# A change to a kernel

A Trainium2 kernel in raw Bass. Each change is traced through the code before it is run; then its result is given, and at the end why.

## The inputs

From the reference program:

~~~python
D_MODEL = 2048
BATCH = 1
SEQ = 256
DEPTH = 2
N_MIXERS = 2
NORM_EPS = 1e-6
ATT_HEADS = 16
ATT_HEAD_DIM = D_MODEL // ATT_HEADS
ATT_WIDTH = ATT_HEADS * ATT_HEAD_DIM
MOBA_BLOCK = 256
MOBA_TOPK = 3
MOBA_QCHUNK = 16
ROPE_THETA = 10000.0
MLSTM_HEADS = 8
MLSTM_V_WIDTH = 2 * D_MODEL
MLSTM_V_DIM = MLSTM_V_WIDTH // MLSTM_HEADS
MLSTM_QK_DIM = MLSTM_V_DIM // 2
MLSTM_QK_WIDTH = MLSTM_HEADS * MLSTM_QK_DIM
MLSTM_CONV = 4
MLSTM_CHUNK = 64
MLSTM_IN_WIDTH = 2 * MLSTM_QK_WIDTH + 3 * MLSTM_V_WIDTH + 2 * MLSTM_HEADS
kernel_name = "hybrid_moba_mlstm_adaln"
_drawn_inputs = setup_inputs
def setup_inputs(seed: int = 0) -> dict:
    key = jax.random.key(seed)
    ks = jax.random.split(key, 16)
    d = D_MODEL
    n_att = (DEPTH + 1) // 2
    n_ml = DEPTH // 2
    nrm = jax.random.normal
    x = nrm(ks[0], (BATCH, SEQ, d), jnp.float32)
    c = nrm(ks[1], (BATCH, d), jnp.float32)
    norm_w = 1.0 + 0.02 * nrm(ks[2], (DEPTH, d), jnp.float32)
    ada_w = nrm(ks[3], (DEPTH, d, 3 * d), jnp.float32) * d ** -0.5
    ada_b = 0.02 * nrm(ks[4], (DEPTH, 3 * d), jnp.float32)
    att_w_in = nrm(ks[5], (n_att, d, 4 * ATT_WIDTH), jnp.float32) * d ** -0.5
    att_q_norm = 1.0 + 0.02 * nrm(ks[6], (n_att, ATT_HEAD_DIM), jnp.float32)
    att_k_norm = 1.0 + 0.02 * nrm(ks[7], (n_att, ATT_HEAD_DIM), jnp.float32)
    att_w_out = nrm(ks[8], (n_att, ATT_WIDTH, d), jnp.float32) * ATT_WIDTH ** -0.5
    mlstm_w_in = nrm(ks[9], (n_ml, d, MLSTM_IN_WIDTH), jnp.float32) * d ** -0.5
    i_bias = 0.1 * nrm(ks[10], (n_ml, MLSTM_HEADS), jnp.float32)
    f_bias = 3.0 + 3.0 * jax.random.uniform(ks[11], (n_ml, MLSTM_HEADS), jnp.float32)
    mlstm_gate_b = jnp.concatenate([i_bias, f_bias], axis=-1)
    mlstm_conv_w = nrm(ks[12], (n_ml, MLSTM_CONV, 2 * MLSTM_QK_WIDTH), jnp.float32) * MLSTM_CONV ** -0.5
    mlstm_norm_w = 1.0 + 0.02 * nrm(ks[13], (n_ml, MLSTM_V_WIDTH), jnp.float32)
    mlstm_w_out = nrm(ks[14], (n_ml, MLSTM_V_WIDTH, d), jnp.float32) * MLSTM_V_WIDTH ** -0.5
    return {"x": x, "c": c, "norm_w": norm_w, "ada_w": ada_w, "ada_b": ada_b,
            "att_w_in": att_w_in, "att_q_norm": att_q_norm, "att_k_norm": att_k_norm,
            "att_w_out": att_w_out, "mlstm_w_in": mlstm_w_in, "mlstm_gate_b": mlstm_gate_b,
            "mlstm_conv_w": mlstm_conv_w, "mlstm_norm_w": mlstm_norm_w, "mlstm_w_out": mlstm_w_out}
def setup_inputs(seed=0):
    import zlib
    import numpy as np
    out = dict(_drawn_inputs(seed))
    spreads = {}
    factors = {'norm_w': 6.063, 'att_q_norm': 8.0, 'att_k_norm': 8.0, 'mlstm_norm_w': 8.0}
    for name, (base, spread) in spreads.items():
        noise = np.random.default_rng([zlib.crc32(name.encode()), seed]).standard_normal(out[name].shape)
        drawn = base * np.exp(spread * noise) if base else spread * noise
        out[name] = __import__('jax').numpy.asarray(drawn.astype(out[name].dtype))
    for name, factor in factors.items():
        out[name] = (out[name] * factor).astype(out[name].dtype)
    return out
~~~

## The kernel

This version passes the check below. Parts that the changes do not touch are left out, as marked.

~~~python
from contextlib import ExitStack
import concourse.bass as bass
from concourse import mybir
ALU = mybir.AluOpType
ACT = mybir.ActivationFunctionType
AX = mybir.AxisListType
F32 = mybir.dt.float32
F32R = mybir.dt.float32r
BF16 = mybir.dt.bfloat16
P = 128
D = 2048
SEQ = 256
NT = SEQ // P
KT = D // P
# ... lines 15 to 26 left out
KG = 2
UNIT = KT // KG
BODY = 5 * UNIT
HEAD = 4 * UNIT
LEAD = 5
NG0 = HEAD + (G0 - 1) * BODY + UNIT
NG = NG0 + HEAD + (H1 - 1) * BODY + UNIT
ADA_SLOTS = 4
CHUNKS = D // NC
C_ID, C_TRI, C_MASK, C_COS, C_SIN = 0, P, 3 * P, 4 * P, 4 * P + NT * HD
C_ALL = 4 * P + 2 * NT * HD
def build(nc, x, c, norm_w, ada_w, ada_b, att_w_in, att_q_norm, att_k_norm, att_w_out,
# ... lines 39 to 48 left out
    with ctx:
# ... lines 50 to 147 left out
        shift_flat = shift_c[:].rearrange("p l t -> p (l t)")
        conv_flat = conv_c[:].rearrange("p j k -> p (j k)")
        neg_m_flat = neg_m[:].rearrange("p t h -> p (t h)")
        floor_flat = floor_m[:]
        BC_BANK = (0, 1, 3)
        proj = [[ctx.enter_context(nc.psum_tensor(f"proj{a}{t}", [P, NC], F32)) for t in range(NT)]
                for a in range(2)]
        mix = [ctx.enter_context(nc.psum_tensor(f"mix{i}", [P, NC], F32)) for i in range(4)]
        def sem(name):
            return ctx.enter_context(nc.semaphore(name))
        consts_in, rows_in, norms_in, gates_in = (sem(n) for n in (
            "consts_in", "rows_in", "norms_in", "gates_in"))
        x_in, x_again, ones_set, rows_turned = (sem(n) for n in (
            "x_in", "x_again", "ones_set", "rows_turned"))
        cond_ready, rows_out, masks_ready, rope_table = (sem(n) for n in (
            "cond_ready", "rows_out", "masks_ready", "rope_table"))
        pad_zeroed, half_set, hi_ready, lo_ready = (sem(n) for n in (
            "pad_zeroed", "half_set", "hi_ready", "lo_ready"))
        granule_used, ada_tile, ada_bias_in, ada_summed = (sem(n) for n in (
            "granule_used", "ada_tile", "ada_bias_in", "ada_summed"))
        gate_out, mod_out, bias_zeroed, in_evac = (sem(n) for n in (
            "gate_out", "mod_out", "bias_zeroed", "in_evac"))
        out_part, out_evac, xsq_ready, xss_ready = (sem(n) for n in (
            "out_part", "out_evac", "xsq_ready", "xss_ready"))
        xrs_step, xn_act, xn_dve, ht_done = (sem(n) for n in (
            "xrs_step", "xn_act", "xn_dve", "ht_done"))
        h_act, h_ready, rope_part, rope_done = (sem(n) for n in (
            "h_act", "h_ready", "rope_part", "rope_done"))
        qk_rs_step, qkt_done, qkT_ready, s0_done = (sem(n) for n in (
            "qk_rs_step", "qkt_done", "qkT_ready", "s0_done"))
        max_step, p0_ready, inv0_ready, pt0_done = (sem(n) for n in (
            "max_step", "p0_ready", "inv0_ready", "pt0_done"))
        pT0_ready, pv0_done, y_done, yt_done = (sem(n) for n in (
            "pT0_ready", "pv0_done", "y_done", "yt_done"))
        y_hi_ready, y_lo_ready, gate_hi_ready, gate_lo_ready = (sem(n) for n in (
            "y_hi_ready", "y_lo_ready", "gate_hi_ready", "gate_lo_ready"))
        gates_done, g_step, g_act, cum_done = (sem(n) for n in (
            "gates_done", "g_step", "g_act", "cum_done"))
        row_step, bc_done, bc_ready, m_done = (sem(n) for n in (
            "row_step", "bc_done", "bc_ready", "m_done"))
        neg_m_ready, floor_ready, conv_step, qk1_ready = (sem(n) for n in (
            "neg_m_ready", "floor_ready", "conv_step", "qk1_ready"))
        s1_done, d1_ready, p1_ready, den_step = (sem(n) for n in (
            "s1_done", "d1_ready", "p1_ready", "den_step"))
        pt1_done, pT1_ready, pv1_done, sq1_ready = (sem(n) for n in (
            "pt1_done", "pT1_ready", "pv1_done", "sq1_ready"))
        coef_step, y_part, x1_step, x1_chunk = (sem(n) for n in (
            "coef_step", "y_part", "x1_step", "x1_chunk"))
        stored, stream_zeroed, gate_summed = (sem(n) for n in (
            "stored", "stream_zeroed", "gate_summed"))
        raw_in = [ctx.enter_context(nc.semaphore(f"raw_in{i}")) for i in range(LEAD)]
        ada_in = [ctx.enter_context(nc.semaphore(f"ada_in{i}")) for i in range(ADA_SLOTS)]
        def wait(eng, sem, value):
            if not isinstance(value, int) or value > 0:
                eng.wait_ge(sem, value)
        def number(it, c):
            return it * BODY + c
        def fills(it, c):
            return it * (BODY // LEAD) + (c // LEAD + 1)
        MOD, GATE = 0, 1
        ADA_LOOP = 4 * KT
        ADA_GATE0 = ADA_LOOP + (G0 - 2) * 2 * KT
        ADA_GATE1 = ADA_GATE0 + 2 * KT
        def ada_at(count, span):
            at = {}
# ... lines 213 to 219 stand in the diff
                return 3, i - MIXED
            block, j = i // 6, i % 6
            return (j // 2, 2 * block + j % 2) if block == 3 else (j % 3, 2 * block + j // 3)
        H_STEPS = (2, 3)
        LO_STEPS = (5, 6, 8, 9, 10, 12)
# ... lines 225 to 231 stand in the diff
            wait(sp, lo_ready, number(it, c) - LEAD + 1)
            sp.dma_start(raw[:, c % LEAD, :].rearrange("p (t n) -> p t n", t=tiles), src
                         ).then_inc(raw_in[c % LEAD], 16)
        def load_in0(sp, g, it, c, i):
            u, t0 = i // UNIT, KG * (i % UNIT)
            load_raw(sp, it, c, w_in0[:, t0:t0 + KG, bass.ds(u * D + g * NC, NC)])
        def load_in1(sp, h, it, c, i):
            u, t0 = i // UNIT, KG * (i % UNIT)
            if u == 0:
                half, t0 = i // 4, 2 * KG * (i % 4)
                load_raw(sp, it, c, w_in1[:, t0:t0 + 2 * KG, bass.ds(h * DK + half * QK1, DK)], 2 * KG)
            else:
                load_raw(sp, it, c, w_in1[:, t0:t0 + KG, bass.ds(2 * QK1 + (u - 1) * VW1 + h * DV, NC)])
        def load_out(sp, w, g, it, c, q):
            t0 = KG * (q % 2)
            load_raw(sp, it, c, w[:, bass.ds(g * 4 + t0, KG), (q // 2) * NC:(q // 2 + 1) * NC])
        def load_ada(sp, layer, kind, b, it, first, a):
            n = first + a
            cols = [slice(0, 2), bass.ds(b * NC, NC)] if kind == MOD else [slice(2, 3), bass.ds(b * 2 * NC, 2 * NC)]
            if a % KT == 0:
                wait(sp, ada_tile, it * (2 * KT) + (n - KT + 1))
                bias = ada_bias[0:1] if kind == MOD else ada_bias[0:1].rearrange("p s n -> p (s n)")
                sp.dma_start(bias, ada_rows[layer:layer + 1, cols[0], cols[1]]).then_inc(ada_bias_in, 16)
            wait(sp, ada_tile, it * (2 * KT) + (n - ADA_SLOTS + 1))
            dst = ada_raw[:, n % ADA_SLOTS]
            if kind == GATE:
                dst = dst.rearrange("p s n -> p (s n)")
            sp.dma_start(dst, ada[layer][:, a % KT, cols[0], cols[1]]).then_inc(ada_in[n % ADA_SLOTS], 16)
        def sp_group0(sp, it, ada_granule, at):
            for i in range(BODY):
                if i < HEAD:
                    load_in0(sp, it + 1, it, HEAD + i, i)
                else:
                    load_out(sp, w_out0, it, it, HEAD + i, i - HEAD)
                for a in at.get(i - LEAD, []):
                    ada_granule(a)
        def sp_group1(sp, it):
            for i in range(BODY):
                if i < HEAD:
                    load_in1(sp, it + 1, it, NG0 + HEAD + i, i)
                else:
                    load_out(sp, w_out1, it, it, NG0 + HEAD + i, i - HEAD)
        def sp_program(sp):
            sp.dma_start(const[:], consts[:, 0:C_COS]).then_inc(consts_in, 16)
            sp.dma_start(rows_c, c[0].rearrange("(t p) -> t p", p=P)).then_inc(rows_in, 16)
            sp.dma_start(rows_n, norm_w.rearrange("l (t p) -> (l t) p", p=P)).then_inc(rows_in, 16)
            sp.dma_start(rows_v, mlstm_norm_w[0].rearrange("(t p) -> t p", p=P)).then_inc(rows_in, 16)
            sp.dma_start(conv_rows, mlstm_conv_w[0]).then_inc(rows_in, 16)
            sp.wait_ge(bias_zeroed, 1)
            def mixed_granule(i):
                u, r = head0(i)
                load_in0(sp, 0, 0, i, u * UNIT + r)
            for b in range(4):
                for a in range(KT):
                    load_ada(sp, 0, MOD, b, 0, b * KT, a)
                    if b == 0 and a == 4:
                        sp.dma_start(stream[:], x_v).then_inc(x_in, 16)
                    for i in mixed_at(b, a + 1):
                        mixed_granule(i)
                if b == 0:
                    sp.dma_start(trig, consts[:, C_COS:C_ALL].rearrange("p (s t d) -> p s t d", s=2, t=NT)
                                 ).then_inc(norms_in, 16)
                    for i, w in enumerate((att_q_norm, att_k_norm)):
                        sp.dma_start(qk_norm[:, i, :], w[0:1, :].to_broadcast([P, HD])).then_inc(norms_in, 16)
            mixed_granule(MIXED - 1)
            for i in range(MIXED, HEAD):
                load_in0(sp, 0, 0, i, i)
            sp.dma_start(gate_b[:], mlstm_gate_b[0:1, :].to_broadcast([P, 2 * H1])).then_inc(gates_in, 16)
            sp.dma_start(gate_w[:], w_in1[:, :, 2 * QK1 + 3 * VW1:]).then_inc(gates_in, 16)
            with sp.Fori(0, G0 - 2) as it:
                sp_group0(sp, it, lambda a: load_ada(sp, 1, MOD, it * 2 + a // KT, it, ADA_LOOP, a), AT_LOOP)
            sp_group0(sp, G0 - 2, lambda a: load_ada(sp, 0, GATE, a // KT, 0, ADA_GATE0, a), AT_GATE0)
            base = HEAD + (G0 - 1) * BODY
            for q in range(UNIT):
                load_out(sp, w_out0, G0 - 1, 0, base + q, q)
            sp.wait_ge(ada_tile, ADA_GATE1)
            for q in range(CHUNKS):
                sp.dma_start(ada_raw[:, q], x_v[:, :, q * NC:(q + 1) * NC]).then_inc(x_again, 16)
            for i in range(HEAD):
                load_in1(sp, 0, 0, NG0 + i, i)
                for a in AT_GATE1.get(i - LEAD, []):
                    if a == 0:
                        sp.wait_ge(x1_chunk, CHUNKS)
                    load_ada(sp, 1, GATE, a // KT, 0, ADA_GATE1, a)
            with sp.Fori(0, H1 - 2) as it:
                sp_group1(sp, it)
            sp_group1(sp, H1 - 2)
            base = NG0 + HEAD + (H1 - 1) * BODY
            for q in range(UNIT):
                load_out(sp, w_out1, H1 - 1, 0, base + q, q)
            for q in range(CHUNKS):
                sp.wait_ge(out_evac, 2 + CHUNKS * (G0 + H1 - 1) + q + 1)
                sp.dma_start(out_v[:, :, q * NC:(q + 1) * NC], stream[:, :, q * NC:(q + 1) * NC]
                             ).then_inc(stored, 16)
            sp.wait_ge(stored, 16 * CHUNKS)
        def hi(act, it, c):
            act.wait_ge(raw_in[c % LEAD], fills(it, c) * 16)
            wait(act, granule_used, number(it, c) - LEAD + 1)
            act.activation(w_hi[:, c % LEAD, :], raw[:, c % LEAD, :], ACT.Copy).then_inc(hi_ready, 1)
        def norm_act(act, layer):
            for q in range(CHUNKS):
                if layer == 0:
                    act.wait_ge(x_in, 16)
                else:
                    act.wait_ge(x1_chunk, q + 1)
                for t in range(NT):
                    act.activation(xn[:, t, q * NC:(q + 1) * NC], stream[:, t, q * NC:(q + 1) * NC],
# ... lines 339 to 344 stand in the diff
            return mix[q % 4] if layer else mix[3 - q % 2]
        def h_make(act, layer, q):
            act.wait_ge(mod_out, q // 2 + 1 if layer == 0 else 2 * CHUNKS)
            act.wait_ge(ht_done, UNIT * layer + q + 1)
            wait(act, h_ready, UNIT * layer + q - 1)
            for k in range(2):
                kt = 2 * q + k
                ps = turn_bank(layer, q)[:, k * SEQ:(k + 1) * SEQ]
                act.activation(h_hi[:, kt, :], ps, ACT.Identity, scale=scale_c[:, layer, kt:kt + 1],
                               bias=shift_c[:, layer, kt:kt + 1])
                act.activation(h_full[:, q % 2, k * SEQ:(k + 1) * SEQ], ps, ACT.Identity,
                               scale=scale_c[:, layer, kt:kt + 1],
                               bias=shift_c[:, layer, kt:kt + 1]).then_inc(h_act, 1)
        def q_evac(act, g, end):
            wait(act, s0_done, g)
            qk_evac(act, g, 0, end)
        def qk_evac(act, g, u, end):
            act.wait_ge(granule_used, end)
            for t in range(NT):
                act.activation(qk_in[:, u, t].rearrange("p h d -> p (h d)"), proj[u % 2][t][:], ACT.Copy)
            wait(act, in_evac, 4 * g + u)
            for t in range(NT):
                for h in range(HG):
                    i = (u * NT + t) * HG + h
                    op = act.activation(dump0[:, t, h], proj[u % 2][t][:, h * HD:(h + 1) * HD],
                                        ACT.Square, accum_out=qk_ss[:, i:i + 1])
            op.then_inc(in_evac, 1)
        def copy_evac(act, u, end, dst, func=ACT.Copy, banks=None):
            act.wait_ge(granule_used, end)
            for t in range(NT):
                op = act.activation(dst[:, t, :], (banks or proj[u % 2])[t][:], func)
            op.then_inc(in_evac, 1)
        def qkT_evac(act, g):
            act.wait_ge(qkt_done, g + 1)
            for h in range(HG):
                op = act.activation(qkT[:, h].rearrange("p s t -> p (s t)"), mix[h][:], ACT.Copy)
            op.then_inc(qkT_ready, 1)
        def exp0(act, g):
            act.wait_ge(max_step, 2 * g + 2)
            for h in range(HG):
                for t in range(NT):
                    a, b = (0, P) if t == 0 else (P, 3 * P)
                    i = t * HG + h
                    op = act.activation(p0[:, h, a:b], mix[h][:, a:b], ACT.Exp, scale=q_scale[:, i:i + 1],
                                        bias=neg_max[:, i:i + 1], accum_out=row_sum[:, i:i + 1])
            op.then_inc(p0_ready, 1)
        def pT0_evac(act, g):
            act.wait_ge(pt0_done, g + 1)
            for h in range(HG):
                op = act.activation(pT0[:, h, :], mix[h][:, 0:3 * P], ACT.Copy)
            op.then_inc(pT0_ready, 1)
        def y_hi_act(act, n, scales=None, y_hi=y_hi):
            act.wait_ge(yt_done, n + 1)
            for f in range(4):
                op = act.activation(y_hi[:, f, :], mix[2 + f // 2][:, (f % 2) * SEQ:(f % 2 + 1) * SEQ], ACT.Copy,
                                    **({} if scales is None else {"scale": vnorm_c[:, bass.ds(scales * 4 + f, 1)]}))
            op.then_inc(y_hi_ready, 1)
        def gate_evac(act, bank, b):
            act.wait_ge(gate_summed, b + 1)
            act.activation(gate[:, (b % CHUNKS) * NC:(b % CHUNKS + 1) * NC], mix[bank][:], ACT.Copy
                           ).then_inc(gate_out, 1)
        def act_group0(act, g, it, base):
            def end(u):
                return number(it, base + UNIT * (u + 1))
            tasks = {7: [lambda: q_evac(act, g, end(0))],
# ... lines 410 to 437 left out
        def squares1(act, h):
            act.wait_ge(pv1_done, h + 1)
            for t in range(NT):
                op = act.activation(y1[:, t, :], mix[2 + t][:], ACT.Square, accum_out=ss1[:, t:t + 1])
            op.then_inc(sq1_ready, 1)
        def bc_evac(act, heads):
            for h in heads:
                act.wait_ge(bc_done, h + 1)
                act.activation(a_bc[:, h, :], mix[BC_BANK[h % 3]][:, 0:3 * P], ACT.Copy).then_inc(bc_ready, 1)
        def act_group1(act, h, it, base):
            def end(u):
                return number(it, base + UNIT * (u + 1))
            return {7: [lambda: conv_in(act, h, end(0))],
                    12: [lambda: silu_qk(act, h)],
                    14: [lambda: decay1(act, h)],
                    15: [lambda: copy_evac(act, 1, end(1), v1)],
                    17: [lambda: pT1_evac(act, h)],
                    19: [lambda: squares1(act, h)],
                    23: [lambda: copy_evac(act, 2, end(2), o1, ACT.Sigmoid)],
                    31: [lambda: copy_evac(act, 3, end(3), z1, ACT.Silu)]}
        def run(eng, prepare, it, base, n, tasks, start=0):
            for i in range(start, n):
                prepare(eng, it, base + i + LEAD)
                for task in tasks.get(i, []):
                    task()
        def merged(*tables):
            out = {}
            for t in tables:
                for i, tasks in t.items():
                    out.setdefault(i, []).extend(tasks)
            return out
        def gate_tasks(fn, places, b0):
            return {p: [lambda j=j, bank=bank: fn(bank, b0 + j)] for j, (p, bank) in enumerate(places)}
        def act_program(act):
            act.wait_ge(consts_in, 16)
            act.activation(mask_b[:], const[:, C_MASK:C_MASK + P], ACT.Copy)
            act.activation(ident_b[:], ident, ACT.Copy).then_inc(masks_ready, 1)
            act.wait_ge(rows_turned, 1)
            act.activation(cond[:], proj[1][0][:, 0:KT], ACT.Silu).then_inc(cond_ready, 1)
            norm_act(act, 0)
            for b in range(4):
                for i in range(5):
                    hi(act, 0, 6 * b + i)
                h_make(act, 0, 2 * b)
                h_make(act, 0, 2 * b + 1)
                hi(act, 0, 6 * b + 5)
            ends = {19: lambda: q_evac(act, 0, 20), 21: lambda: qk_evac(act, 0, 1, 22),
                    23: lambda: copy_evac(act, 2, 24, v0, banks=mix)}
            for i in range(19, MIXED):
                hi(act, 0, i + LEAD)
                if i in ends:
                    ends[i]()
            z_copy = lambda end: copy_evac(act, 3, end, z0.rearrange("p t h d -> p t (h d)"), ACT.Silu)
            run(act, hi, 0, 0, HEAD, {
                25: [lambda: qkT_evac(act, 0)], 27: [lambda: exp0(act, 0)], 30: [lambda: pT0_evac(act, 0)],
                31: [lambda: z_copy(HEAD)]}, MIXED)
            act.wait_ge(gates_in, 32)
            act.activation(gate_hi[:], gate_w[:], ACT.Copy).then_inc(gate_hi_ready, 1)
            with act.Fori(0, G0 - 2) as it:
                run(act, hi, it, HEAD, BODY, merged(
                    {1: [lambda: y_hi_act(act, it)]}, act_group0(act, it + 1, it, HEAD)))
            it = G0 - 2
            run(act, hi, it, HEAD, BODY, merged(
                {1: [lambda: y_hi_act(act, it)], 34: [lambda: y_hi_act(act, G0 - 1, None, y_hi_last)]},
                act_group0(act, G0 - 1, it, HEAD),
# ... lines 503 to 509 stand in the diff
                 11: [lambda: floor_exp(act), lambda: bc_evac(act, (0, 1, 2))],
                 12: [lambda: bc_evac(act, (3, 4, 5))], 13: [lambda: bc_evac(act, (6, 7))]},
                act_group1(act, 0, 0, NG0),
                gate_tasks(lambda bank, b: gate_evac(act, bank, b), SUM_GATE1, CHUNKS)))
            with act.Fori(0, H1 - 2) as it:
                run(act, hi, it, NG0 + HEAD, BODY, merged(
                    {1: [lambda: y_hi_act(act, it + G0, it)]}, act_group1(act, it + 1, it, NG0 + HEAD)))
            it = H1 - 2
            run(act, hi, it, NG0 + HEAD, BODY, merged(
                {1: [lambda: y_hi_act(act, it + G0, it)],
                 34: [lambda: y_hi_act(act, G0 + H1 - 1, H1 - 1, y_hi_last)]},
                act_group1(act, H1 - 1, it, NG0 + HEAD)))
            run(act, hi, 0, NG0 + HEAD + (H1 - 1) * BODY, UNIT - LEAD, {})
        def lo(dve, it, c):
            dve.wait_ge(hi_ready, number(it, c) + 1)
            dve.tensor_tensor(w_lo[:, c % LEAD, :], raw[:, c % LEAD, :], w_hi[:, c % LEAD, :].bitcast(F32),
                              ALU.subtract).then_inc(lo_ready, 1)
        def take_ada(dve, it, first, a):
            n = first + a
            dve.wait_ge(ada_in[n % ADA_SLOTS], it * (2 * KT // ADA_SLOTS * 16) + (n // ADA_SLOTS + 1) * 16)
            t, flat = a % KT, "p s n -> p (s n)"
            w, sum_ = ada_raw[:, n % ADA_SLOTS].rearrange(flat), ada_acc[:, a // KT % 2].rearrange(flat)
            if t:
                dve.wait_ge(ada_tile, it * (2 * KT) + n)
                other = sum_
            else:
                if first >= ADA_GATE1:
                    dve.wait_ge(gate_summed, 2 * (a // KT + 1))
                else:
                    wait(dve, ada_summed, it * 2 + (n // KT - 1))
                dve.wait_ge(ada_bias_in, it * 32 + (n // KT + 1) * 16)
                other = ada_bias[:].rearrange(flat)
            dve.scalar_tensor_tensor(out=sum_, in0=w, scalar=cond[:, t:t + 1], in1=other,
                                     op0=ALU.mult, op1=ALU.add).then_inc(ada_tile, 1)
        def ada_tasks(dve, it, first, at):
            return {i: [lambda a=a: take_ada(dve, it, first, a) for a in g] for i, g in at.items()}
        def mod_evac(dve, bank, k, layer, b):
            dve.wait_ge(ada_summed, k + 1)
            at = bass.ds(b * 4 + layer * KT, 4)
            dve.tensor_copy(shift_flat[:, at], mix[bank][:, 0:4])
            dve.scalar_tensor_tensor(out=scale_flat[:, at], in0=mix[bank][:, 4:8], scalar=1.0, in1=norm_c[:, at],
                                     op0=ALU.add, op1=ALU.mult).then_inc(mod_out, 1)
        def norm_sum(dve, layer):
            dve.wait_ge(xsq_ready, NT * CHUNKS * (layer + 1))
            dve.tensor_reduce(xss, xsq, AX.X, ALU.add).then_inc(xss_ready, 1)
# ... lines 555 to 560 stand in the diff
            dve.wait_ge(h_act, KT * layer + 2 * (q + 1))
            dve.tensor_tensor(h_lo[:, 2 * q:2 * q + 2, :].rearrange("p k t -> p (k t)"), h_full[:, q % 2, :],
                              h_hi[:, 2 * q:2 * q + 2, :].rearrange("p k t -> p (k t)").bitcast(F32),
                              ALU.subtract).then_inc(h_ready, 1)
        def rope_tables(dve):
            dve.wait_ge(norms_in, 48)
            half = HD // 2
            for i in range(2):
                for t in range(NT):
                    dve.tensor_tensor(rope_a[:, i, t, :], trig[:, 0, t, :], qk_norm[:, i, :], ALU.mult)
                    dve.tensor_tensor(rope_b[:, i, t, 0:half], trig[:, 1, t, 0:half], qk_norm[:, i, half:HD], ALU.mult)
                    op = dve.tensor_tensor(rope_b[:, i, t, half:HD], trig[:, 1, t, half:HD], qk_norm[:, i, 0:half],
                                           ALU.mult)
            op.then_inc(rope_table, 1)
        def rope(dve, g, u):
            half = HD // 2
            dve.wait_ge(in_evac, 4 * g + u + 1)
            wait(dve, rope_done, 2 * g + u)
            if u == 0:
                wait(dve, pv0_done, g)
            src, dst = qk_in[:, u], rot[:, u]
            for t in range(NT):
                dve.tensor_tensor(dst[:, t], src[:, t], rope_a[:, u, t:t + 1, :].to_broadcast([P, HG, HD]), ALU.mult)
                dve.tensor_tensor(swapped[:, t, :, 0:half], src[:, t, :, half:HD],
                                  rope_b[:, u, t:t + 1, 0:half].to_broadcast([P, HG, half]), ALU.mult)
                op = dve.tensor_tensor(swapped[:, t, :, half:HD], src[:, t, :, 0:half],
                                       rope_b[:, u, t:t + 1, half:HD].to_broadcast([P, HG, half]), ALU.mult)
            op.then_inc(rope_part, 1)
            dve.wait_ge(rope_part, 3 * g + 1 + u)
            flat = "p t h d -> p (t h d)"
            op = dve.tensor_tensor(dst.rearrange(flat), dst.rearrange(flat), swapped.rearrange(flat), ALU.add)
            if u == 1:
                op.then_inc(rope_part, 1)
                dve.wait_ge(rope_part, 3 * g + 3)
                dve.wait_ge(qk_rs_step, 3 * g + 3)
                rs = qk_rs[:, 8:16].rearrange("p (n o) -> p n o", o=1).to_broadcast([P, 8, HD])
                op = dve.tensor_tensor(dst.rearrange("p t h d -> p (t h) d"), dst.rearrange("p t h d -> p (t h) d"),
                                       rs, ALU.mult)
            op.then_inc(rope_done, 1)
        def max0(dve, g):
            dve.wait_ge(s0_done, g + 1)
            for h in range(HG):
                for t in range(NT):
                    a, b = (0, P) if t == 0 else (P, 3 * P)
                    dve.reduce_max(row_max[:, t * HG + h:t * HG + h + 1], mix[h][:, a:b], AX.X)
            dve.tensor_scalar(q_scale, qk_rs[:, 0:8], SCALE0, None, ALU.mult).then_inc(max_step, 1)
            dve.wait_ge(max_step, 2 * g + 1)
            dve.scalar_tensor_tensor(out=neg_max, in0=row_max, scalar=-1.0, in1=q_scale,
                                     op0=ALU.mult, op1=ALU.mult).then_inc(max_step, 1)
        def inv0(dve, g):
            dve.wait_ge(p0_ready, g + 1)
            dve.reciprocal(inv_sum, row_sum).then_inc(inv0_ready, 1)
        def y0_out(dve, g):
            dve.wait_ge(pv0_done, g + 1)
            dve.wait_ge(inv0_ready, g + 1)
            dve.wait_ge(in_evac, 4 * g + 4)
            for t in range(NT):
                for h in range(HG):
                    i = t * HG + h
                    op = dve.scalar_tensor_tensor(out=y0[:, t, h * HD:(h + 1) * HD], in0=mix[t][:, h * HD:(h + 1) * HD],
                                                  scalar=inv_sum[:, i:i + 1], in1=z0[:, t, h], op0=ALU.mult,
                                                  op1=ALU.mult)
            op.then_inc(y_done, 1)
        def y_lo_dve(dve, n, scales=None, y_hi=y_hi, y_lo=y_lo):
            dve.wait_ge(y_hi_ready, n + 1)
# ... lines 626 to 736 left out
            dve.wait_ge(cum_done, 1)
            dve.tensor_copy(cum_f, mix[0][0:H1, 0:SEQ]).then_inc(row_step, 1)
            dve.wait_ge(row_step, 1)
            dve.tensor_tensor(a_row, mix[1][0:H1, 0:SEQ], cum_f, ALU.subtract).then_inc(row_step, 1)
            dve.wait_ge(row_step, 2)
            dve.tensor_tensor_scan(out=m_row, data0=a_row, data1=a_row, initial=0.0, op0=ALU.max, op1=ALU.max
                                   ).then_inc(row_step, 1)
            dve.wait_ge(row_step, 3)
            dve.tensor_tensor(m_tot, cum_f, m_row, ALU.add).then_inc(row_step, 1)
        def dve_group0(dve, g, y_at):
            return {8: [lambda: rope(dve, g, 0)], 16: [lambda: rope(dve, g, 1)], 22: [lambda: max0(dve, g)],
                    25: [lambda: inv0(dve, g)], y_at: [lambda: y0_out(dve, g)]}
        def dve_group1(dve, h, y_at):
            return merged({8 + tap: [lambda tap=tap: conv(dve, h, tap)] for tap in range(TAPS)},
                          {14: [lambda: p1_out(dve, h)], 24: [lambda: y1_part(dve, h)], y_at: [lambda: y1_out(dve, h)]})
        def dve_program(dve):
            dve.wait_ge(rows_turned, 1)
            dve.tensor_copy(norm_c[:], proj[0][0][:, 32:64])
            dve.tensor_copy(vnorm_c[:], proj[0][0][:, 64:96])
            dve.tensor_copy(conv_flat, proj[0][1][:, 0:P]).then_inc(rows_out, 1)
            dve.wait_ge(rows_out, 1)
            dve.wait_ge(cond_ready, 1)
            for b in range(5):
                for a in range(KT):
                    if b < 4:
                        take_ada(dve, 0, 0, b * KT + a)
                    if b == 0 and a == 8:
                        norm_sum(dve, 0)
                    if b == 0 and a == 10:
                        norm_scale(dve, 0)
                    if b == 1 and a == 14:
                        rope_tables(dve)
                    if b > 0 and a == 0:
                        mod_evac(dve, 2, b - 1, 0, b - 1)
                    if b > 0 and a in H_STEPS:
                        h_rest(dve, 0, 2 * (b - 1) + H_STEPS.index(a))
                    for i in mixed_at(b, a):
                        lo(dve, 0, i)
            dve.wait_ge(rope_table, 1)
            turned = {20: lambda: rope(dve, 0, 0), 22: lambda: rope(dve, 0, 1)}
            for i in range(19, MIXED):
                lo(dve, 0, i + LEAD)
                if i in turned:
                    turned[i]()
            run(dve, lo, 0, 0, HEAD, {27: [lambda: max0(dve, 0)], 28: [lambda: inv0(dve, 0)],
                                      31: [lambda: y0_out(dve, 0)]}, MIXED)
            dve.wait_ge(gate_hi_ready, 1)
            dve.tensor_tensor(gate_lo[:], gate_w[:], gate_hi[:].bitcast(F32), ALU.subtract).then_inc(gate_lo_ready, 1)
            dve.wait_ge(stream_zeroed, 1)
            def evacs0(it):
                return {HEAD + 2 * q + 1: [lambda q=q: out_evac0(dve, it, q, number(it, HEAD + HEAD + 2 * q + 2))]
                        for q in range(CHUNKS)}
            with dve.Fori(0, G0 - 2) as it:
                run(dve, lo, it, HEAD, BODY, merged(
                    {1: [lambda: y_lo_dve(dve, it)]}, dve_group0(dve, it + 1, 32), evacs0(it),
                    ada_tasks(dve, it, ADA_LOOP, AT_LOOP),
                    {p: [lambda j=j, bank=bank: mod_evac(dve, bank, it * 2 + (4 + j), 1, it * 2 + j)]
                     for j, (p, bank) in enumerate(SUM_LOOP)}))
            it = G0 - 2
            run(dve, lo, it, HEAD, BODY, merged(
                {1: [lambda: y_lo_dve(dve, it)], 34: [lambda: y_lo_dve(dve, G0 - 1, None, y_hi_last, y_lo_last)]},
                dve_group0(dve, it + 1, 32), evacs0(it), ada_tasks(dve, 0, ADA_GATE0, AT_GATE0)))
            dve.wait_ge(gate_out, CHUNKS)
            dve.wait_ge(x_again, 16 * CHUNKS)
            run(dve, lo, 0, HEAD + (G0 - 1) * BODY, UNIT, {
                2 * q + 1: [lambda q=q: out_evac0(dve, G0 - 1, q, HEAD + (G0 - 1) * BODY + 2 * q + 2), lambda q=q: layer0_end(dve, q)]
# ... lines 803 to 809 stand in the diff
                {7: [lambda: gates_a(dve)], 8: [lambda: gates_b(dve)], 9: [lambda: gates_c(dve)],
                 10: [lambda: gates_rows(dve)]},
                dve_group1(dve, 0, 31), ada_tasks(dve, 0, ADA_GATE1, AT_GATE1)))
            dve.wait_ge(gate_out, 2 * CHUNKS)
            def evacs1(it):
                return {HEAD + 2 * q + 1: [lambda q=q: out_evac1(dve, it + G0, q, number(it, NG0 + HEAD + HEAD + 2 * q + 2))]
                        for q in range(CHUNKS)}
            with dve.Fori(0, H1 - 2) as it:
                run(dve, lo, it, NG0 + HEAD, BODY, merged(
                    {1: [lambda: y_lo_dve(dve, it + G0, it)]}, dve_group1(dve, it + 1, 32), evacs1(it)))
            it = H1 - 2
            run(dve, lo, it, NG0 + HEAD, BODY, merged(
                {1: [lambda: y_lo_dve(dve, it + G0, it)],
                 34: [lambda: y_lo_dve(dve, G0 + H1 - 1, H1 - 1, y_hi_last, y_lo_last)]},
                dve_group1(dve, it + 1, 32), evacs1(it)))
            base = NG0 + HEAD + (H1 - 1) * BODY
            for i in range(UNIT):
                if i < UNIT - LEAD:
                    lo(dve, 0, base + i + LEAD)
                if i % 2:
                    out_evac1(dve, G0 + H1 - 1, i // 2, base + i + 1)
        def gpsimd_program(pool):
            pool.memset(ada_bias[:], 0.0).then_inc(bias_zeroed, 1)
            pool.memset(ones[:], 1.0).then_inc(ones_set, 1)
            pool.memset(eps_c[:], EPS)
            pool.memset(per_hd[:], 1.0 / HD)
            pool.memset(per_dv[:], 1.0 / DV)
            pool.memset(neg_half[:], -0.5).then_inc(half_set, 1)
            pool.memset(qk_pad[:, :, 0:TAPS - 1], 0.0).then_inc(pad_zeroed, 1)
            pool.wait_ge(half_set, 1)
            def norm_power(layer):
                pool.wait_ge(xss_ready, layer + 1)
                pool.tensor_scalar(xrs, xss, 1.0 / D, EPS, ALU.mult, ALU.add).then_inc(xrs_step, 1)
                pool.wait_ge(xrs_step, 2 * layer + 1)
                pool.tensor_tensor(xrs, xrs, neg_half[:, 0:2], ALU.pow).then_inc(xrs_step, 1)
            norm_power(0)
            pool.wait_ge(xn_act, CHUNKS)
            pool.wait_ge(xn_dve, CHUNKS)
            pool.memset(stream[:, 0, :], 0.0)
            pool.memset(stream[:, 1, :], 0.0).then_inc(out_evac, 2)
            pool.wait_ge(out_evac, 2)
            pool.sem_inc(stream_zeroed, 1)
            with pool.Fori(0, G0) as g:
                pool.wait_ge(in_evac, 4 * g + 2)
                pool.tensor_tensor(qk_rs, qk_ss, per_hd[:], ALU.mult).then_inc(qk_rs_step, 1)
                pool.wait_ge(qk_rs_step, 3 * g + 1)
                pool.tensor_tensor(qk_rs, qk_rs, eps_c[:], ALU.add).then_inc(qk_rs_step, 1)
                pool.wait_ge(qk_rs_step, 3 * g + 2)
                pool.tensor_tensor(qk_rs, qk_rs, neg_half[:, 0:16], ALU.pow).then_inc(qk_rs_step, 1)
            norm_power(1)
            with pool.Fori(0, H1) as h:
                pool.wait_ge(sq1_ready, h + 1)
                pool.wait_ge(den_step, 3 * h + 3)
                pool.tensor_tensor(t1, inv1, inv1, ALU.mult).then_inc(coef_step, 1)
                for n, (operand, op) in enumerate(((ss1, ALU.mult), (per_dv[:], ALU.mult),
                                                   (eps_c[:, 0:NT], ALU.add), (neg_half[:, 0:NT], ALU.pow))):
                    pool.wait_ge(coef_step, 6 * h + (n + 1))
                    pool.tensor_tensor(t1, t1, operand, op).then_inc(coef_step, 1)
                pool.wait_ge(coef_step, 6 * h + 5)
                pool.tensor_tensor(coef1, t1, inv1, ALU.mult).then_inc(coef_step, 1)
        def slot(w, c, k):
            return w[:, c % LEAD, k * NC:(k + 1) * NC]
        def three(pe, out_, a_hi, a_lo, b_hi, b_lo, start, stop, **kw):
            pe.matmul(out_, a_hi, b_hi, start=start, stop=False, **kw)
            pe.matmul(out_, a_hi, b_lo, start=False, stop=False, **kw)
            return pe.matmul(out_, a_lo, b_hi, start=False, stop=stop, **kw)
# ... lines 876 to 924 left out
        def turn_x(pe, layer, q):
            pe.wait_ge(xn_act, CHUNKS * layer + q // 2 + 1)
            pe.wait_ge(xn_dve, CHUNKS * layer + q // 2 + 1)
            before = q - (4 if layer else 2)
            if before >= 0:
                pe.wait_ge(h_act, KT * layer + 2 * (before + 1))
            for k in range(2):
                for t in range(NT):
                    kt = 2 * q + k
                    op = pe.transpose(turn_bank(layer, q)[:, k * SEQ + t * P:k * SEQ + (t + 1) * P],
# ... lines 935 to 942 left out
        def gate_sum(pe, bank, b):
            first = (ADA_GATE0 if b < CHUNKS else ADA_GATE1) // KT
            pe.wait_ge(ada_tile, (first + b % CHUNKS // 2 + 1) * KT)
# ... lines 946 to 1014 left out
        def turn_m(pe):
            pe.wait_ge(row_step, 4)
            for i, row in enumerate((m_row, m_tot)):
# ... lines 1018 to 1057 left out
        def pe_segment(pe, it, base, layer, group, o, tasks, out_too, before=None):
            for i in range(BODY if out_too else HEAD):
                u, r = i // UNIT, i % UNIT
                if u < 4 and r == 0:
                    unit_wait(pe, group * 4 + (4 * G0 * layer + u), u, o)
                if before and u == 0:
                    before(i)
                if u == 4:
                    granule_out(pe, o, it, base + i, r, group * 4 + (4 * G0 * layer + 4))
                elif u == 0 and layer == 1:
# ... lines 1068 to 1072 left out
        def pe_program(pe):
# ... lines 1074 to 1094 left out
            with pe.Fori(0, G0 - 2) as it:
                (p0_at, b0), (p1_at, b1) = SUM_LOOP
# ... lines 1097 to 1107 left out
            for q in range(UNIT):
                granule_out(pe, G0 - 1, 0, HEAD + (G0 - 1) * BODY + q, q, None, y_hi_last, y_lo_last)
            pe.wait_ge(gate_out, CHUNKS)
            def rest_of_h(i):
                for q in {1: [4, 5], 2: [6, 7]}.get(i, []):
                    turn_x(pe, 1, q)
                pe.wait_ge(h_ready, UNIT + min(UNIT, 2 * (i + 1)))
# ... lines 1115 to 1132 left out
            for q in range(UNIT):
# ... lines 1134 to 1182 left out
~~~

## The check

Each version is built for the chip and then run in the instruction-level simulator with its race detector on. The run must end, and the outputs must be finite and agree with the reference within bounds. A version can fail by a data race, a semaphore race, a deadlock, NaN or inf, wrong values, a read of memory that it has not written, or a refusal by the build. The simulator fills memory that was never written with NaN and refuses most reads of bytes that still belong to an earlier tile.

## Change 1, to the kernel above

~~~diff
--- before.py
+++ after.py
@@ -213,7 +213,11 @@
             for a in range(count):
                 at.setdefault(a * span // count, []).append(a)
             return at
-        AT_LOOP, AT_GATE0, AT_GATE1 = ada_at(2 * KT, 35), ada_at(2 * KT, 32), ada_at(2 * KT, 27)
+        def two_blocks(first, second):
+            return {p + a: [n * KT + a] for n, p in enumerate((first, second)) for a in range(KT)}
+        AT_LOOP = two_blocks(0, 19)
+        AT_GATE0 = two_blocks(0, 19)
+        AT_GATE1 = ada_at(2 * KT, 27)
         MIXED = 3 * UNIT
         def head0(i):
             if i >= MIXED:
@@ -225,7 +229,7 @@
         def mixed_at(b, a):
             steps = LO_STEPS if b else range(KT - 6, KT)
             return [i for j, i in enumerate(range(6 * b - 1, 6 * b + 5)) if steps[j] == a and 0 <= i < MIXED]
-        SUM_LOOP = [(18, 3), (38, 3)]
+        SUM_LOOP = [(18, 3), (36, 3)]
         SUM_GATE0 = [(18, 3), (19, 2), (36, 3), (37, 2)]
         SUM_GATE1 = [(16, 3), (17, 3), (28, 0), (29, 1)]
         def load_raw(sp, it, c, src, tiles=KG):
@@ -339,6 +343,9 @@
                                    ACT.Square, accum_out=xsq[:, t, q:q + 1]).then_inc(xsq_ready, 1)
             act.wait_ge(xrs_step, 2 * (layer + 1))
             for q in range(CHUNKS):
+                if layer == 1 and q > 1:
+                    h_make(act, 1, 2 * (q - 2))
+                    h_make(act, 1, 2 * (q - 2) + 1)
                 act.activation(xn[:, 0, q * NC:(q + 1) * NC], stream[:, 0, q * NC:(q + 1) * NC],
                                ACT.Copy, scale=xrs[:, 0:1]).then_inc(xn_act, 1)
         def turn_bank(layer, q):
@@ -503,7 +510,7 @@
                 gate_tasks(lambda bank, b: gate_evac(act, bank, b), SUM_GATE0, 0)))
             run(act, hi, 0, HEAD + (G0 - 1) * BODY, UNIT, {})
             norm_act(act, 1)
-            for q in range(UNIT):
+            for q in range(4, UNIT):
                 h_make(act, 1, q)
             run(act, hi, 0, NG0, HEAD, merged(
                 {8: [lambda: gates_exp(act)], 9: [lambda: gates_ln(act)],
@@ -555,6 +562,9 @@
         def norm_scale(dve, layer):
             dve.wait_ge(xrs_step, 2 * (layer + 1))
             for q in range(CHUNKS):
+                if layer == 1 and q > 1:
+                    h_rest(dve, 1, 2 * (q - 2))
+                    h_rest(dve, 1, 2 * (q - 2) + 1)
                 dve.tensor_scalar(xn[:, 1, q * NC:(q + 1) * NC], stream[:, 1, q * NC:(q + 1) * NC],
                                   xrs[:, 1:2], None, ALU.mult).then_inc(xn_dve, 1)
         def h_rest(dve, layer, q):
@@ -803,7 +813,7 @@
                 for q in range(CHUNKS)})
             norm_sum(dve, 1)
             norm_scale(dve, 1)
-            for q in range(UNIT):
+            for q in range(4, UNIT):
                 h_rest(dve, 1, q)
             dve.wait_ge(pad_zeroed, 1)
             run(dve, lo, 0, NG0, HEAD, merged(
~~~

### Trace

1. The hunks, in order.
- Hunk 1: `AT_LOOP` and `AT_GATE0` become `two_blocks(0, 19)`; `AT_GATE1` is unchanged. Touches the timing of `ada_raw`, `ada_bias`, `ada_acc`, `ada_in`, `ada_bias_in`, `ada_tile`.
- Hunk 2: the second entry of `SUM_LOOP` moves from position 38 to 36, still bank `mix[3]`.
- Hunk 3: `norm_act` with layer 1 runs `h_make` 0,1 before chunk 2 and 2,3 before chunk 3. Touches `h_hi`, `h_full`, `h_act`, `mix[0..3]`, `xn_act`.
- Hunk 4: the ACT loop after it covers only q = 4..7.
- Hunk 5: `norm_scale` interleaves `h_rest` 0..3 in the same way. Touches `h_lo`, `h_ready`, `xn_dve`.
- Hunk 6: the DVE loop after it covers only q = 4..7.

2. Constants. UNIT = 8, HEAD = 32, BODY = 40, KT = 16. `bass.ds(u * D + g * NC, NC)` and 16 heads in chunks of NC give CHUNKS = 4 and G0 = 4 (HG = 4), with NC = 512. ADA_LOOP = 64, ADA_GATE0 = 128, ADA_GATE1 = 160. `two_blocks` gives keys 0..15 for a = 0..15 and keys 19..34 for a = 16..31, so 32 distinct entries. SP uses `at.get(i - LEAD)` with i up to 39, so key 34 is still reached at i = 39. No tile is lost.

3. Can an ADA slot be overwritten early? `load_ada` waits for `ada_tile` at n - 3 (plus it*32), so tile n - 4 in the same slot is consumed. The DVE count per slot is n//4 + 1 times 16: n = 64 waits 272 and n = 80 waits 336. One increment group per slot is in flight. The bias waits for n - 15, the first tile of the previous block, which is its only reader. These depend on n, not on position. Closed.

4. Can `ada_acc` be overwritten before PE sums it? At t = 0, `wait(dve, ada_summed, it * 2 + (n // KT - 1))`. For it = 0 this waits 3 and 4, for it = 1 it waits 5 and 6, and for GATE0 7 and 8. The loop sums bring the total to 8. Each wait covers the block two earlier, which used the same half. GATE1 waits `gate_summed` 2 and 4. Closed.

5. Do SP and DVE lock each other? SP at i issues raw granule i, which needs `lo` of granule i - 5 (DVE position i - 10), then ADA of position i - 5, which needs the tile four back (position i - 9 or earlier). DVE at position p first does `lo` of granule p + 5, whose load stands before ADA p on SP. Position 0: SP i = 5. Position 19: i = 24. Position 34: i = 39, needing position 30. Everything needed lies earlier. Closed.

6. Is each block ready for its sum? The first finishes at DVE 15 and is summed at PE 18. The second finishes at DVE 34 and is summed at 36. DVE up to 34 needs, through `lo` and ACT's `hi`, at most the granule at PE position 34; `out_evac0` of q = 0 at position 33 waits on the granule at PE position 33. The next one, position 35, waits for PE 35. So PE at 36 depends on DVE 34, which depends on PE 34. `mod_evac` at DVE 36 then waits for the sum at PE 36. No cycle shows.

7. In the GATE0 iteration, DVE 34 runs `y_lo_dve(... y_hi_last ...)` before ADA tile a = 31 (merge order). It needs `y_hi_ready`, which ACT gives at 34 after `yt_done`. `gate_sum` at 36 now waits for `ada_tile` 160, reached only after that `y_lo`; formerly the last tile stood at 31. Could the y transpose stand after `gate_sum` at 36 on PE? It writes `mix[2]` and `mix[3]`; the sum at 36 also writes `mix[3]`, and its evacuation is on ACT at 36, behind `y_hi_act` at 34. A transpose after the sum would have to overwrite an unread sum or wait for an evacuation that waits for the transpose. The transpose must therefore precede the sum, and DVE 34 gets its input. The transpose line is left out; the printed consumers fix its side.

8. Is `mix[3]` free at 36 in the loop? Its attention uses are the q and k transposes, scores, max, exp and the transposed probabilities. `pT0_evac` precedes the pv product, which precedes `y0_out` at DVE 32 (`pv0_done`), and that product's result is in `mix[t]`, t = 0, 1. The next y transpose into `mix[3]` is read by `y_hi_act` at position 1 of the next trip. A transpose standing before 38 would have been destroyed by the old sum at 38, so it comes later. Output chunks: the PE bank lines are left out, but GATE0 uses `mix[3]` at 36 during the same output granules. Closed as far as printed lines reach.

9. ACT in layer 1. After `xrs_step` 4 it writes chunks 0 and 1 (`xn_act` 5, 6). `h_make(1,0)` waits `mod_out` 8 (4 before the loop plus 4 in it), `ht_done` 9, `h_ready` 7. `turn_x(1,0)` and `(1,1)` need `xn` counts 5; `(1,2)` and `(1,3)` need 6. These are available, since both engines write chunks 0 and 1 first. DVE writes 0, 1, then `h_rest` 0 waits `h_act` 18, given by `h_make` 0.

10. Second pair: `h_make(1,2)` waits `ht_done` 11 and `h_ready` 9, and `h_make(1,3)` waits `h_ready` 10. `h_rest` 0 and 1 stand on DVE before chunk 2, with no need for ACT chunk 2. DVE then waits `h_act` 22 and 24 for `h_rest` 2, 3; ACT gives these before its chunk 3. Both then write chunk 3 (counts 8). Closed.

11. Last four: PE at i = 0 waits `h_ready` 10, satisfied by `h_rest` 0, 1. At i = 1 `turn_x` 4 and 5 need counts 7 and `h_act` 18 and 20, then `h_ready` 12, from `h_rest` 2, 3. At i = 2, turns 6 and 7 need counts 8 and `h_act` 22 and 24; `h_ready` 14 comes from `h_make` 4, 5, whose turns were at i = 1. At i = 3, 16. Weights for NG0+0..4 are prepared before the norm by the UNIT run on ACT and DVE. The PE turns for q = 0..3 are in left-out lines; `rest_of_h` covers only 4..7.

12. Buffers. `h_full` has two halves: `h_make(q)` waits for `h_ready` 8+q-1, so `h_rest(q-2)` is done. `turn_x(4)` rewrites `mix[0]` after `h_act` 18, the last reader. `h_hi` and `h_lo` of layer 0 were last read in group 3's projection, and their first four tiles, which then hold the last y (`y_hi_last`, `y_lo_last`), in the tail that precedes `x1_chunk`. New is that `xn` and `stream` chunks 2, 3 are touched after `h_make` 0: their bytes are disjoint from those of `h_hi`, `h_lo` and `h_full`. Earlier, `xn` chunks 2 and 3 were already live across those writes for turns 4..7, and `stream` must outlive the norm as the residual. Allocation lines are left out. Same-tile ACT-to-DVE reads go through `h_act`. Closed.

13. Operands: no new instruction form appears, and calls are neither duplicated nor dropped: q = 0..3 and 4..7 give `h_act` 32 and `h_ready` 16. `h_make` and `h_rest` are defined before they run.

14. Weighing. No fault was found. The riskiest new access is the interleaved `h_make`/`h_rest` chain, where a cross wait could deadlock; it closes by both engines writing chunks 0 and 1 before the first `h_make` or `h_rest` and by `h_ready` 9 coming before DVE chunk 2. Second is the sum at 36 on `mix[3]`, partly resting on left-out PE lines. A pass is expected.

Verdict before the run: it passes the check (chance of passing: 88 in 100).

### Result

The version passed the check.

## Why change 1 passed

A near version deadlocked:

~~~text
DeadlockException: Deadlock detected!
simulate(): machine quiescent with 39 timeline(s) still parked — deadlock:
  core 0 I-2142: parked on SemWait { wait: SyncWait { sync_type: semaphore, id: 116, ant_name: Some("granule_used"), wait_mode: sem_ge_reg, wait_value: None, wait_reg: Some("Activation_tmp_2139") }, receive_overhead_ns: 8 }
  core 0 I-3886: parked on SemWait { wait: SyncWait { sync_type: semaphore, id: 186, ant_name: Some("ada_in2"), wait_mode: sem_ge_reg, wait_value: None, wait_reg: Some("DVE_tmp_3858") }, receive_overhead_ns: 11 }
[cut]
~~~

From that version to this one:

~~~diff
--- before.py
+++ after.py
@@ -216,5 +216,5 @@
         def two_blocks(first, second):
             return {p + a: [n * KT + a] for n, p in enumerate((first, second)) for a in range(KT)}
-        AT_LOOP = two_blocks(0, 21)
+        AT_LOOP = two_blocks(0, 19)
         AT_GATE0 = two_blocks(0, 19)
         AT_GATE1 = ada_at(2 * KT, 27)
@@ -230,5 +230,5 @@
             steps = LO_STEPS if b else range(KT - 6, KT)
             return [i for j, i in enumerate(range(6 * b - 1, 6 * b + 5)) if steps[j] == a and 0 <= i < MIXED]
-        SUM_LOOP = [(18, 3), (38, 3)]
+        SUM_LOOP = [(18, 3), (36, 3)]
         SUM_GATE0 = [(18, 3), (19, 2), (36, 3), (37, 2)]
         SUM_GATE1 = [(16, 3), (17, 3), (28, 0), (29, 1)]
~~~

SP serves ADA tiles with `for a in at.get(i - LEAD, [])` for i from 0 to 39. With `LEAD = 5` the highest key it reaches is 34. DVE takes tiles at their own positions, up to 39. A key of 35 or more is therefore consumed but never loaded in that trip.

`AT_LOOP = two_blocks(0, 19)` gives keys 0 to 15 and 19 to 34, so the last of the 32 tiles is issued at i = 39.

The near version had `two_blocks(0, 21)`, with second keys 21 to 36. Keys 35 and 36 hold a = 30 and 31. For a = 30, n = 64 + 30 = 94, and 94 % 4 = 2. In the first trip `take_ada` wants (94 // 4 + 1) * 16 = 384, while loads up to n = 90 give 368. The message shows a DVE register wait parked on `ada_in2`, which fits this tile. DVE then stops feeding `lo_ready`. The trip number is not printed.

The rule comes from the code: every key of `AT_LOOP` and `AT_GATE0` must be at most BODY - 1 - LEAD = 34; for `AT_GATE1`, which SP reads in a loop of HEAD granules, the bound is HEAD - 1 - LEAD = 26. `SUM_LOOP` at 36 follows the last tile at 34. The old 38 would also follow it, so that edit is not what removes the deadlock.

In the layer 1 interleave, both engines write chunks 0 and 1 before any `h_make` or `h_rest`, so the first turns can run.

On a chip. No chip run of this version is shown, and a pass in the simulator leaves that open.

The trace in hindsight. The forecast was right. Step 2 decided it: "key 34 is still reached at i = 39. No tile is lost" is the bound that the near version breaks. The closing step ranked the `h_make`/`h_rest` chain as riskiest instead and did not name this bound. One clause of step 11 is wrong: it says that `h_ready` 14 comes from `h_make` 4, 5, but `h_make` raises `h_act`, and `h_rest` 4, 5 on DVE raise `h_ready` after it; the order found there still holds. 

Step 2 took NC, HG and G0 from left-out constants. Steps 7, 8, 11 and 12 leaned on left-out PE or allocation lines. The pass settles in the simulator the doubts about the place of the transpose at 34, about `mix[3]` at 36, and about the first four turns.

To carry over. When a table of tile positions is moved and the producer reads it shifted by a lead inside a fixed-length loop, check that the largest key plus the lead stays inside the loop, since the consumer reaches keys the producer cannot.
